# A change to a kernel

A Trainium2 kernel in Tile. Each change is traced through the code before it is run; then its result is given, and at the end why.

## The inputs

From the reference program:

~~~python
D_MODEL = 1024
BATCH = 1
SEQ = 1024
DEPTH = 1
D_MIX = D_MODEL
D_MLSTM = D_MIX // 2
D_SSM = D_MIX - D_MLSTM
MLSTM_HEADS = 4
MLSTM_DV = D_MLSTM // MLSTM_HEADS
MLSTM_DQK = MLSTM_DV // 2
MLSTM_CHUNK = 128
QK_CONV = 5
SSM_GROUP = 16
SSM_GROUPS = D_SSM // SSM_GROUP
SSM_STATE = 64
D_FF = 2816
N_SUB = 3
DEEP_ALPHA = (2.0 * DEPTH) ** 0.25
DEEP_BETA = (8.0 * DEPTH) ** -0.25
LN_EPS = 1e-5
F_BIAS_LO = 3.0
F_BIAS_HI = 6.0
LOG_STEP_MIN = math.log(1e-3)
LOG_STEP_MAX = math.log(1e-1)
Q_COLS = MLSTM_HEADS * MLSTM_DQK
K_COLS = MLSTM_HEADS * MLSTM_DQK
V_COLS = D_MLSTM
O_COLS = D_MLSTM
IG_COLS = 2 * MLSTM_HEADS
FG_COLS = 2 * MLSTM_HEADS
U_COLS = D_SSM
SPLIT_POINTS = (Q_COLS, Q_COLS + K_COLS, Q_COLS + K_COLS + V_COLS,
                Q_COLS + K_COLS + V_COLS + O_COLS,
                Q_COLS + K_COLS + V_COLS + O_COLS + IG_COLS,
                Q_COLS + K_COLS + V_COLS + O_COLS + IG_COLS + FG_COLS)
_first_inputs = setup_inputs
~~~

The reference program's inputs, by name, type and shape:

~~~text
x: float32 [1, 1024, 1024]
c: float32 [1, 1024]
w_ada: float32 [1, 1024, 9216]
b_ada: float32 [1, 9216]
ffn1_w_up: float32 [1, 1024, 5632]
ffn1_w_down: float32 [1, 2816, 1024]
ln1_g: float32 [1, 1024]
ln1_b: float32 [1, 1024]
w_in: float32 [1, 1024, 2064]
b_in: float32 [1, 2064]
qk_conv_w: float32 [1, 5, 512]
qk_conv_b: float32 [1, 512]
mlstm_norm_g: float32 [1, 512]
ssm_lam_re: float32 [1, 2, 32, 64]
ssm_lam_im: float32 [1, 2, 32, 64]
ssm_log_step: float32 [1, 2, 32]
ssm_b_re: float32 [1, 32, 64, 16]
ssm_b_im: float32 [1, 32, 64, 16]
ssm_c_re: float32 [1, 2, 32, 16, 64]
ssm_c_im: float32 [1, 2, 32, 16, 64]
ssm_d: float32 [1, 512]
ssm_glu_w: float32 [1, 512, 512]
ssm_glu_b: float32 [1, 512]
ssm_norm_g: float32 [1, 512]
w_out: float32 [1, 1024, 1024]
ln2_g: float32 [1, 1024]
ln2_b: float32 [1, 1024]
ffn2_w_up: float32 [1, 1024, 5632]
ffn2_w_down: float32 [1, 2816, 1024]
ln3_g: float32 [1, 1024]
ln3_b: float32 [1, 1024]
~~~

## The kernel

This version passes the check below. Parts that the changes do not touch are left out, as marked.

~~~python
import math
from contextlib import ExitStack
import concourse.bass as bass
import concourse.tile as tile
from concourse import mybir
F32 = mybir.dt.float32
F32R = mybir.dt.float32r
I32 = mybir.dt.int32
AF = mybir.ActivationFunctionType
OP = mybir.AluOpType
AX = mybir.AxisListType
PSUM = bass.MemoryType.PSUM
DRAM = bass.MemoryType.DRAM
D = 1024
S = 1024
KD = D // 128
HT = 512
FF = 2816
NF = FF // 128
ALPHA = 2.0 ** 0.25
EPS = 1e-5
LN_EPS_S = EPS / (ALPHA * ALPHA)
NPLAIN = {0: 3, 2: 3}
NSLOT = 99
VECS = (("c", 8), ("b_ada", 72), ("ln1_g", 8), ("ln1_b", 8), ("ln2_g", 8), ("ln2_b", 8), ("ln3_g", 8), ("ln3_b", 8),
        ("b_f", 9), ("conv_w", 20), ("conv_b", 4), ("mlstm_norm_g", 4), ("glu_bn", 8), ("ssm_d", 4),
        ("lam_re", 32), ("lam_im", 32), ("log_step", 32))
NTAIL = 4
AHEAD_SPLIT = 5
AHEAD_LOAD = 5
def mm3(nc, out, ah, al, bh, bl, first, last):
    nc.tensor.matmul(out, al, bh, start=first, stop=False)
    nc.tensor.matmul(out, ah, bl, start=False, stop=False)
    nc.tensor.matmul(out, ah, bh, start=False, stop=last)
class Slot:
    def __init__(self, K, name):
        self.K, self.name, self.live = K, name, False
    def __del__(self):
        if self.live:
            K, n = self.K, self.name
            K.slots -= 1
            K.empty.append(max(K.nc.ready.get(n, 0.0), K.nc.read.get(n, 0.0)))
class Ref:
    def __init__(self, ap, slot):
        self.ap, self.slot = ap, slot
    def __getitem__(self, i):
        return Ref(self.ap[i], self.slot)
    def __getattr__(self, name):
        a = getattr(self.ap, name)
        return (lambda *args, **kw: Ref(a(*args, **kw), self.slot)) if callable(a) else a
# ... lines 51 to 91 left out
    def __init__(self, clock, eng, real, other=None):
        self.clock, self.eng, self.real, self.other = clock, eng, real, other
    def __getattr__(self, name):
        def f(*args, **kw):
            op = Op(self.eng, self.real, name, args, kw)
            if self.other:
                op.alts = (Op(self.other.eng, self.other.real, name, args, kw),)
            self.clock.add(op)
        return f
SETS = {AF.Silu: 1, AF.Exp: 2, AF.Tanh: 2, AF.Ln: 3, AF.Gelu_apprx_tanh: 4, AF.Sigmoid: 5}
class Clock:
    def __init__(self, K, nc):
        self.K = K
        self.t = {e: 0.0 for e in "tvapd"}
        self.ready, self.read, self.by = {}, {}, {}
        self.fill, self.set = None, None
        self.tensor, self.vector = Engine(self, "t", nc.tensor), Engine(self, "v", nc.vector)
        self.scalar, self.gpsimd = Engine(self, "a", nc.scalar), Engine(self, "p", nc.gpsimd)
        self.sync = Engine(self, "d", nc.sync)
        self.any = Engine(self, "v", nc.vector, self.gpsimd)
    def taken(self, op):
        return sum(not x.live for x in op.slots)
    def when(self, op):
        n = self.taken(op)
        return max([self.known(op)] + self.K.empty[:n]) if n else self.known(op)
    def known(self, op):
        r = self.ready
        if op.eng == "d":
            return max([r.get(x, 0.0) for x in op.r] + [r.get(x, 0.0) for x in op.w if self.by.get(x) != "d"]
                       + [self.read.get(x, 0.0) for x in op.w])
        a = max([r.get(x, 0.0) for x in op.r | op.w if op.eng != "t" or self.by.get(x) != "t"] + [0.0])
        return max([a] + [self.read.get(x, 0.0) for x in op.w])
    def add(self, op):
        if self.fill is not None:
            self.fill.append(op)
        else:
            self.K.make_room(self.taken(op))
            self.put(op)
    def affine(self, out, x, scale, bias, quick=False):
        op = Op("a", self.scalar.real, "activation", (out, x, AF.Identity), {"bias": bias, "scale": scale})
        a = (out, x, scale, bias), {"op0": OP.mult, "op1": OP.add}
        op.alts = (Op("v", self.vector.real, "tensor_scalar", *a), Op("p", self.gpsimd.real, "tensor_scalar", *a))[:2 - quick]
        self.add(op)
    def scale(self, out, x, scale):
        op = Op("a", self.scalar.real, "activation", (out, x, AF.Copy), {"scale": scale})
        op.alts = (Op("v", self.vector.real, "tensor_scalar", (out, x, scale, None), {"op0": OP.mult}),)
        self.add(op)
    def copy(self, out, x):
        op = Op("a", self.scalar.real, "activation", (out, x, AF.Copy), {})
        op.alts = (Op("v", self.vector.real, "tensor_copy", (out, x), {}),)
        self.add(op)
    def pick(self, op):
        if op.alts:
            t, r = self.t, self.when(op)
            return min((op,) + op.alts, key=lambda o: max(t[o.eng], r) + o.cost)
        return op
    def put(self, op):
        op = self.pick(op)
        t, e = self.t, op.eng
        t0 = max(t[e], self.when(op), t["t"] - 1.0)
        t1 = t0 + op.cost
        if op.func and op.func != self.set:
            self.set = op.func
            t1 += 1.3
        t[e] = t1
        lat = 2.0 if e == "d" else 0.12
        for x in op.w:
            self.ready[x] = t1 + lat
            self.by[x] = e
        for x in op.r - op.w:
            self.read[x] = max(self.read.get(x, 0.0), t1 + lat)
        self.K.slots += self.taken(op)
        for x in op.slots:
            if not x.live:
                x.live = True
                self.K.empty.pop(0)
        op.emit()
class Job:
    def __init__(self, chunk, run, drain=(), pre=None):
        self.chunk, self.run, self.drain, self.pre = chunk, run, drain, pre
class Stream:
    def __init__(self, K):
        self.K, self.chunks, self.raws, self.ws, self.uses, self.nl, self.ns = K, [], {}, {}, {}, 0, 0
    def get(self, c):
        u = self.uses[c] = self.uses.get(c, 1) - 1
        return self.ws[c] if u else self.ws.pop(c)
    def add(self, src, n, uses=1):
        self.uses[len(self.chunks)] = uses
        def fn(c):
            self.ws[c] = self.split(self.raws.pop(c)[0], n)
        self.chunks.append(((src,), n, fn))
        return len(self.chunks) - 1
    def split(self, r, n=512):
        K = self.K
        wh, wl = K.S(dt=F32R), K.S(dt=F32R)
        K.nc.copy(wh[:, :n], r[:, :n])
        K.nc.any.tensor_tensor(wl[:, :n], r[:, :n], wh[:, :n].bitcast(F32), op=OP.subtract)
        return wh, wl
    def add_pair(self, a11, a12, a21, a22):
        K, V = self.K, self.K.nc.any
        t, c0 = {}, len(self.chunks)
        def new(n):
            t[n] = K.S()
            return t[n]
        def first(c):
            t["a11"], t["a12"], t["a21"], t["a22"] = self.raws.pop(c)
            V.tensor_tensor(new("s1"), t["a21"], t["a22"], op=OP.add)
            V.tensor_tensor(new("s2"), t["s1"], t["a11"], op=OP.subtract)
            V.tensor_tensor(t["a21"], t["a11"], t["a21"], op=OP.subtract)
            part("a11")(c)
        def second(c):
            V.tensor_tensor(new("s4"), t["a12"], t["s2"], op=OP.subtract)
            part("a12")(c)
        def part(n):
            def fn(c):
                self.ws[c] = self.split(t.pop(n))
            return fn
# ... lines 209 to 234 left out
    def add_gated(self, src, y, uses):
        def fn(c):
            r = self.raws.pop(c)[0]
            self.K.drain(("gate",))
            self.K.nc.any.tensor_tensor(r, r, self.K.gate[y], op=OP.mult)
            self.ws[c] = self.split(r)
        self.uses[len(self.chunks)] = uses
        self.chunks.append(((src,), 512, fn))
        return len(self.chunks) - 1
    def load(self, lim):
        while self.nl <= min(lim, len(self.chunks) - 1):
            srcs, n, _ = self.chunks[self.nl]
            if self.nl > self.ns and self.K.slots + len(srcs) > NSLOT - 1:
                break
            rs = []
            for src in srcs:
                r = self.K.S()
                self.K.nc.sync.dma_start(r[:, :n], src)
                rs.append(r)
            self.raws[self.nl] = rs
            self.nl += 1
    def ensure(self, c):
        while self.ns <= min(c + AHEAD_SPLIT, len(self.chunks) - 1):
            if self.ns > c and self.K.slots + SPARE > NSLOT:
                break
            self.load(self.ns)
            self.chunks[self.ns][2](self.ns)
            self.ns += 1
        self.load(c + AHEAD_SPLIT + AHEAD_LOAD)
LANES = {"startl": (3.5, 20), "startx": (3.5, 2), "start": (3.5, 2), "startw": (3.5, 2), "startm": (3.5, 2), "tm": (3.0, 4), "ln0": (3.5, 2), "ev": (3.5, 0), "ln1": (3.5, 3), "gate": (3.0, 4),
         "s50": (3.0, 6), "s51": (3.0, 8), "glu": (3.0, 8), "conv": (2.5, 6), "fin0": (2.5, 6), "fin1": (2.5, 6),
         "fin2": (2.5, 6), "fin3": (2.5, 6), "l0": (3.0, 8), "l1": (3.0, 8), "lv": (3.0, 10), "bg0": (2.0, 3), "bg": (2.0, 6)}
WINDOW = 24
U, Q = ("u0", "u1", "u2", "u3"), ("q2", "q3", "q0", "q1")
IN_ORDER = ([(x, h) for h in range(2) for x in U + ("g",)] + [(x, h) for x in Q for h in range(2)]
# ... lines 270 to 272 left out
NACT = 4
SPARE = 8
START_N = 1
START_A = 4
START_G = (0, 4), (4, 8)
class Lane:
    def __init__(self, margin, spare):
        self.gens, self.q, self.banks, self.margin, self.spare = [], [], {}, margin, spare
class Kern:
    def __init__(self, ctx, tc, I, O, phases=("ffn1", "mixer", "ffn2")):
# ... lines 283 to 285 left out
        per = ctx.enter_context(tc.tile_pool(name="per", bufs=1))
        self.sb = ctx.enter_context(tc.tile_pool(name="sb", bufs=1))
        self.ps = ctx.enter_context(tc.tile_pool(name="ps", bufs=1, space=PSUM))
        dr = ctx.enter_context(tc.tile_pool(name="dram", bufs=1, space=DRAM))
# ... lines 290 to 297 left out
        self.ident = per.tile([128, 128], F32, name="ident")
        self.meanw = per.tile([128, 128], F32, name="meanw")
        self.one = per.tile([128, 1], F32, name="one")
        self.vec = per.tile([128, sum(w for _, w in VECS)], F32, name="vec")
# ... lines 302 to 305 left out
        self.mods = per.tile([128, 72], F32, name="mods")
        self.cact = per.tile([128, KD], F32, name="cact")
        self.gcol = {j: per.tile([128, KD], F32, name=f"gcol{j}") for j in range(3)}
        self.Gp = {j: per.tile([128, KD], F32, name=f"Gp{j}") for j in range(3)}
        self.Bp = {j: per.tile([128, KD], F32, name=f"Bp{j}") for j in range(3)}
        self.r8 = per.tile([128, 32], F32, name="r8")
        self.gcols = per.tile([128, 8, 4, 2, 4], F32, name="gcols")
        self.dec = per.tile([128, 2, 2, 8], F32, name="dec")
        self.tiny = per
        self.Wd = dr.tile([8, 2, 128, 512], F32, name="Wd")
        self.Vd = dr.tile([8, 2, 128, 512], F32, name="Vd")
        self.Ed = dr.tile([8, 2, 128, 512], F32, name="Ed")
        self.Md = dr.tile([4, 8, 16, 8, 128], F32, name="Md")
        self.Xd = dr.tile([D, S], F32, name="Xd")
        self.Td = [dr.tile([7, 128, 512], F32, name=f"Td{i}") for i in range(NF // 2)]
        self.Hd = [dr.tile([128, S], F32, name=f"Hd{i}") for i in range(NF)]
        self.Ud = dr.tile([4, 8, 16, 8, 128], F32, name="Ud")
        self.Yd = dr.tile([4, 8, 16, 8, 128], F32, name="Yd")
        self.Mr = dr.tile([2, 4, S], F32, name="Mr")
        self.Wr = dr.tile([2, 4, S], F32, name="Wr")
        self.Dc = dr.tile([2, 4, 8], F32, name="Dc")
    def S(self, shape=(128, 512), dt=F32):
        t = self.sb.tile(list(shape), dt, name="s", tag="s", bufs=NSLOT)
        return Ref(t, Slot(self, t.tensor.name))
    def make_room(self, n):
        t0 = self.nc.t["t"]
        while n and self.slots + n > NSLOT:
            if not self.pump():
                self.idle(t0)
    def bank(self, hold=False):
        b = self.ps.tile([128, 512], F32, name="b", tag="b", bufs=8)
        n = b.tensor.name
        if self.filling is not None:
            self.filling.banks[n] = hold
        else:
            self.room(1)
            self.take(n)
        return b
    def free(self, *banks):
        for b in banks:
            n = b.tensor.name
            if self.filling is not None:
                self.filling.banks[n] = False
            else:
                self.give(n)
    def take(self, n):
        self.live.add(n)
        self.nc.ready[n] = self.freed.pop(0)
    def give(self, n):
        self.live.discard(n)
        self.freed.append(max(self.nc.ready.get(n, 0.0), self.nc.read.get(n, 0.0)))
    def idle(self, since):
        self.nc.t["t"] += 0.1
        assert self.nc.t["t"] < since + 500, "no lane can go on"
        if self.nc.t["t"] > max(t for e, t in self.nc.t.items() if e != "t"):
            self.tight = True
            self.pump()
            self.tight = False
    def room(self, n):
        t0 = self.nc.t["t"]
        while len(self.live) + n > 8:
            self.full = True
            if not self.pump():
                self.idle(t0)
            self.full = False
    def small(self, n, shape, bufs=2):
        return self.tiny.tile(list(shape), F32, name=n, tag=n, bufs=bufs)
    def later(self, lane, gen):
        if self.nc.fill is not None:
            self.nc.fill.append(lambda: self.lanes[lane].gens.append(gen))
        else:
            self.lanes[lane].gens.append(gen)
    def mark(self, key):
        if self.nc.fill is not None:
            self.nc.fill.append(lambda: self.flags.add(key))
        else:
            self.flags.add(key)
    def wait(self, *keys):
        while not all(k in self.flags for k in keys):
            yield
    def busy(self, *names):
        return any(self.lanes[n].gens or self.lanes[n].q for n in names)
    def refill(self, lane):
        nc = self.nc
        for _ in range(8):
            if len(lane.q) >= WINDOW or not lane.gens:
                return
            nc.fill, self.filling = [], lane
            try:
                next(lane.gens[0])
            except StopIteration:
                lane.gens.pop(0)
            got, nc.fill, self.filling = nc.fill, None, None
            lane.q.extend(got)
            self.settle(lane)
    def issue(self, lane, slack):
        nc, t = self.nc, self.nc.t
        r, w = set(), set()
        for i, op in enumerate(lane.q):
            if callable(op):
                if i == 0:
                    lane.q.pop(0)()
                    return True
                continue
            if not (op.w & r or op.w & w or op.r & w):
                e, when = nc.pick(op).eng, nc.when(op)
                new = [x for x in op.w if x in lane.banks and x not in self.live]
                if new:
                    if self.full or len(self.live) == 8:
                        when = 1e9
                    else:
                        when = max(when, self.freed[0])
                if e == "t":
                    ok = when <= t["t"] + slack / 4
                else:
                    ok = when <= max(t["t"], t[e]) + slack and t[e] <= t["t"] + lane.margin + (20 if e == "d" else 0)
                if ok and nc.taken(op):
                    ok = self.slots + nc.taken(op) <= NSLOT - (0 if self.tight else lane.spare)
                if ok:
                    lane.q.pop(i)
                    for x in new:
                        self.take(x)
                    nc.put(op)
                    self.settle(lane)
                    return True
            r |= op.r
            w |= op.w
        return False
    def settle(self, lane):
        for b in [b for b, hold in lane.banks.items() if not hold and b in self.live]:
            if not any(b in op.r or b in op.w for op in lane.q if not callable(op)):
                self.give(b)
                del lane.banks[b]
    def pump(self):
        done = False
        while self.issue_any():
            done = True
        return done
    def issue_any(self):
        for lane in self.lanes.values():
            self.refill(lane)
        return any(self.issue(lane, slack) for slack in (0.0, 0.2) for lane in self.lanes.values())
    def done(self, what):
        return what in self.flags if isinstance(what, tuple) else not self.busy(what)
    def drain(self, what):
        t0 = self.nc.t["t"]
        while not self.done(what):
            if not self.pump():
                self.idle(t0)
    def run_jobs(self):
        jobs, st = self.jobs, self.st
        np_ = 0
        for i, j in enumerate(jobs):
            while np_ < min(i + 3, len(jobs)):
                if np_ > i and not all(self.done(l) for l in jobs[np_].drain):
                    break
                for l in jobs[np_].drain:
                    self.drain(l)
                if jobs[np_].pre:
                    jobs[np_].pre()
                np_ += 1
            st.ensure(j.chunk)
            for _ in j.run():
                self.pump()
    def consts(self):
        nc, I = self.nc, self.I
        nc.sync.dma_start(self.vec, I["vecs"])
        nc.vector.memset(self.ident, 0.0)
        nc.gpsimd.affine_select(self.ident, self.ident, pattern=[[-1, 128]], compare_op=OP.not_equal,
                                fill=1.0, base=0, channel_multiplier=1)
        nc.vector.memset(self.meanw, 1.0 / D)
        nc.vector.memset(self.one, 1.0)
        nc.scalar.activation(self.cact, self.v["c"], AF.Silu)
    def ada_load(self, j, kd):
        r = []
        for h in range(2):
            w = self.S([128, 4, 128])
            self.nc.sync.dma_start(w, self.I["w_ada"][j, kd, :, 4 * h:4 * h + 4, :])
            r.append(w)
        return r
    def ada(self, js):
        nc = self.nc
        todo = [(j, kd) for j in js for kd in range(KD)]
        ld = [self.ada_load(*todo[0])]
        prev = None
        pa = {}
        def fin(j, kd, acc):
            self.colsum(pa[j][:, kd:kd + 1], acc, self.one)
            if kd == KD - 1:
                nc.vector.tensor_tensor(self.mods[:, j * 8:j * 8 + 8], pa[j][:, :8],
                                        self.v["b_ada"][:, j * 8:j * 8 + 8], op=OP.add)
                self.free(pa[j])
        for i, (j, kd) in enumerate(todo):
            if i + 1 < len(todo):
                ld.append(self.ada_load(*todo[i + 1]))
            w = ld.pop(0)
            if kd % 4 == 0:
                acc4 = self.S([128, 4, 128])
            acc = acc4[:, kd % 4]
            for kc in range(NACT):
                nc.scalar.activation(w[0][:, kc, :], w[0][:, kc, :], AF.Copy, scale=self.cact[:, kc:kc + 1])
            if NACT == 4:
                nc.any.tensor_tensor(w[0][:, 0:2], w[0][:, 0:2], w[0][:, 2:4], op=OP.add)
            prev_ = w[0][:, 0, :]
            for kc in range(NACT, KD):
                nc.vector.scalar_tensor_tensor(acc, w[kc // 4][:, kc % 4, :], self.cact[:, kc:kc + 1], prev_,
                                               op0=OP.mult, op1=OP.add)
                prev_ = acc
                if kc % 2:
                    yield
            nc.any.tensor_tensor(acc, acc, w[0][:, 1, :], op=OP.add)
            if kd == 0:
                pa[j] = self.bank(True)
            if prev:
                fin(*prev)
            prev = (j, kd, acc)
            yield
        yield
        yield
        fin(*prev)
    def mod(self, sub, which):
        j = 3 * sub + which
        return self.mods[:, j * 8:j * 8 + 8]
    def cols(self, sub, half_step):
        f = (0.5 if half_step else 1.0) / ALPHA
        self.nc.vector.tensor_scalar(self.gcol[sub], self.mod(sub, 2), f, f, op0=OP.mult, op1=OP.add)
    def affine(self, sub, g, b):
        V = self.nc.vector
        s1 = self.Gp[sub]
        V.tensor_scalar(s1, self.mod(sub, 1), 1.0, None, op0=OP.add)
        V.tensor_tensor(self.Bp[sub], s1, self.v[b], op=OP.mult)
        V.tensor_tensor(self.Bp[sub], self.Bp[sub], self.mod(sub, 0), op=OP.add)
        V.tensor_tensor(s1, s1, self.v[g], op=OP.mult)
    def colsum(self, out, x, w, start=True, stop=True):
        for c in range(0, 128, 32):
            self.nc.tensor.matmul(out[c:c + 32], x[:, c:c + 32], w, start=start, stop=stop)
    def split_m(self, m, k, h):
        self.Mh[k][h], self.Ml[k][h] = self.st.split(m)
    def rsqrt(self, y, v, t):
        V = self.nc.vector
        V.tensor_copy(t, v.bitcast(I32))
        V.tensor_scalar(t, t, -0.5, 1597463007.0, op0=OP.mult, op1=OP.add)
        V.tensor_copy(y.bitcast(I32), t)
        for _ in range(3):
            V.tensor_tensor(t, y, y, op=OP.mult)
            V.scalar_tensor_tensor(t, t, -0.5, v, op0=OP.mult, op1=OP.mult)
            V.scalar_tensor_tensor(y, t, 1.5, y, op0=OP.add, op1=OP.mult)
    def ln(self, h, g, b, sub, flag):
        nc = self.nc
        V, A, n = nc.vector, nc.any, HT
        R = [r[h] for r in self.R]
        gv, bv = self.v[g], self.v[b]
        yield from self.wait(("affine", sub))
        pm = self.bank(True)
        s0, s1 = self.S(), self.S()
        A.tensor_tensor(s0, R[0], R[1], op=OP.add)
        A.tensor_tensor(s1, R[2], R[3], op=OP.add)
        if flag is not None:
            yield from self.wait(flag)
            R = [r[h] for r in self.R]
        for k in range(4, KD, 2):
            A.tensor_tensor(s0, s0, R[k], op=OP.add)
            A.tensor_tensor(s1, s1, R[k + 1], op=OP.add)
        V.tensor_tensor(s0, s0, s1, op=OP.add)
        nc.tensor.matmul(pm, self.meanw, s0, start=True, stop=True)
        del s0, s1
        yield
        q = []
        for k in range(KD):
            V.tensor_tensor(R[k], R[k], pm, op=OP.subtract)
            sq = self.S()
            nc.scalar.activation(sq, R[k], AF.Square)
            if k < 2:
                q.append(sq)
            else:
                A.tensor_tensor(q[k % 2], q[k % 2], sq, op=OP.add)
            if k % 2:
                yield
        self.free(pm)
        pv = self.bank()
        nt = n // 128
        for t in range(nt):
            for e, x in enumerate(q):
                self.colsum(pv[:, t:t + 1], x[:, t * 128:(t + 1) * 128], self.meanw[:, :1], e == 0, e == len(q) - 1)
        del q, x, sq
        v = self.small("lnv", [128, 3, 4])
        V.tensor_scalar(v[:, 0], pv[:, :nt], LN_EPS_S, None, op0=OP.add)
        self.rsqrt(v[:, 1], v[:, 0], v[:, 2])
        yield
        pr = self.bank(True)
        for t in range(nt):
            nc.tensor.transpose(pr[:, t * 128:(t + 1) * 128], v[:, 1, t:t + 1].to_broadcast([128, 128]), self.ident)
        yield
        for k in range(KD):
            V.tensor_tensor(R[k], R[k], pr, op=OP.mult)
            m = self.S()
            nc.affine(m, R[k], self.Gp[sub][:, k:k + 1], self.Bp[sub][:, k:k + 1])
            self.split_m(m, k, h)
            del m
            if k % 2:
                yield
        self.free(pr)
        self.mark(("m", sub, h))
        for k in range(KD):
            nc.affine(R[k], R[k], gv[:, k:k + 1], bv[:, k:k + 1])
            if sub in (1, 2):
                nc.sync.dma_start(self.Xd[k * 128:(k + 1) * 128, h * HT:(h + 1) * HT], R[k])
            R[k] = self.R[k][h] = None
            if k % 2:
                yield
    def up_jobs(self, w_up, f0, n, sub, skip=0, afirst=0, drains=((), ()), halves=(0, 1)):
        nc, st = self.nc, self.st
        order = [(i, u, h) for i in range(n) for u in range(2) for h in halves]
        if afirst:
            pre = [(i, u) for i in range(afirst) for u in range(2)]
            order = [(i, u, h) for h in range(2) for i, u in pre] + order[4 * afirst:]
        order = [o for o in order if 2 * o[0] + o[1] >= skip]
        idx, seen = {}, set()
        def job(i, u, h, cs):
            def run():
                pt = self.bank()
                ws = [st.get(c) for c in cs]
                for k in range(KD):
                    wh, wl = ws[k // 4]
                    c = slice((k % 4) * 128, (k % 4 + 1) * 128)
                    mm3(nc, pt, wh[:, c], wl[:, c], self.Mh[k][h], self.Ml[k][h], k == 0, k == KD - 1)
                    if k % 2 and k < KD - 1:
                        yield
                self.up_out(i, u, h, pt, sub)
                self.free(pt)
                yield
            return run
        for i, u, h in order:
            if (i, u) not in idx:
                idx[i, u] = [st.add(w_up[f0 + i, u, :, 4 * x:4 * x + 4].rearrange("p k m -> p (k m)"), 512, len(halves))
                             for x in range(2)]
            d = drains[h] if h not in seen else ()
            seen.add(h)
            self.jobs.append(Job(idx[i, u][1], job(i, u, h, idx[i, u]), d))
    def up_out(self, i, u, h, pt, sub, bias=None):
        nc = self.nc
        if u == 0:
            self.sg[i, h] = self.S()
            if bias is None:
                nc.scalar.activation(self.sg[i, h], pt, AF.Silu)
            else:
                nc.scalar.activation(self.sg[i, h], pt, AF.Silu, bias=bias)
        else:
            x = self.sg.pop((i, h))
            if bias is None:
                nc.vector.tensor_tensor(x, x, pt, op=OP.mult)
            else:
                nc.vector.scalar_tensor_tensor(x, pt, bias, x, op0=OP.add, op1=OP.mult)
            self.hidden(sub, i, h, x)
    def hidden(self, sub, f, h, x):
        nc, V = self.nc, self.nc.any
        if f >= 2 * self.npair[sub]:
            nc.sync.dma_start(self.Hd[f][:, h * HT:(h + 1) * HT], x)
            return
        hx, i = self.hx, f // 2
        hx[f, h] = x
        def put(p, x):
            nc.sync.dma_start(self.Td[i][p - 1], x)
        if h == 1:
            put(2 if f % 2 else 1, x)
        elif f % 2:
            put(3, x)
        if not all((2 * i + y, z) in hx for y in range(2) for z in range(2)):
            return
        b12, b11, b22, b21 = (hx.pop((2 * i + y, z)) for y in range(2) for z in range(2))
        t1, t2, t4 = (self.S() for _ in range(3))
        V.tensor_tensor(t1, b12, b11, op=OP.subtract)
        put(5, t1)
        V.tensor_tensor(t2, b22, t1, op=OP.subtract)
        put(6, t2)
        V.tensor_tensor(b12, b22, b12, op=OP.subtract)
        put(7, b12)
        V.tensor_tensor(t4, b21, t2, op=OP.subtract)
        put(4, t4)
    def tokens_mix(self, sub):
        nc = self.nc
        V = nc.any
        yield from self.wait(("m", sub, 0), ("m", sub, 1))
        T = self.T = [[None] * 4 for _ in range(4)]
        for k in range(4):
            x = []
            for kk, h in ((k, 0), (k + 4, 0), (k, 1), (k + 4, 1)):
                x.append(self.S())
                V.tensor_tensor(x[-1], self.Mh[kk][h].bitcast(F32), self.Ml[kk][h].bitcast(F32), op=OP.add)
            b11, b21, b12, b22 = x
            V.tensor_tensor(b11, b12, b11, op=OP.subtract)
            V.tensor_tensor(b12, b22, b12, op=OP.subtract)
            V.tensor_tensor(b22, b22, b11, op=OP.subtract)
            V.tensor_tensor(b21, b21, b22, op=OP.subtract)
            for j, i in enumerate((0, 3, 2, 1)):
                T[j][k] = self.st.split(x[i])
            yield
        self.mark(("t", sub))
    def pair_jobs(self, w_up, f, sub):
        nc, st = self.nc, self.st
        V = nc.vector
        cs = st.add_pair(*(w_up[f, u, :, 4 * y:4 * y + 4].rearrange("p k m -> p (k m)") for u in range(2) for y in range(2)))
        x = {}
        mix, block = {2: 1, 3: 2, 4: 3, 5: 0}, {0: (0, 0), 1: (4, 0), 6: (4, 1)}
        def right(p, k):
            if p in mix:
                return self.T[mix[p]][k]
            k0, h = block[p]
            return self.Mh[k0 + k][h], self.Ml[k0 + k][h]
        def drop(p, k):
            if p in mix:
                self.T[mix[p]][k] = None
            else:
                k0, h = block[p]
                self.Mh[k0 + k][h] = self.Ml[k0 + k][h] = None
        def plus(o, i, b):
            V.tensor_tensor(x[o], x[i], b, op=OP.add)
        def hidden(g, u, h):
            g = x.pop(g)
            nc.any.tensor_tensor(g, g, x.pop(u), op=OP.mult)
            self.hidden(sub, f, h, g)
        def out(p, b):
            if p in (0, 1, 3, 4, 5):
                x[p] = self.S()
            if p == 0:
                nc.copy(x[0], b)
            elif p == 1:
                plus(1, 0, b)
                nc.scalar.activation(x[1], x[1], AF.Silu)
            elif p == 2:
                plus(0, 0, b)
            elif p == 3:
                plus(3, 0, b)
            elif p == 4:
                plus(4, 3, b)
                hidden(1, 4, 0)
            elif p == 5:
                nc.copy(x[5], b)
                nc.any.tensor_tensor(x[0], x[0], x[5], op=OP.add)
                nc.any.tensor_tensor(x[3], x[3], x.pop(5), op=OP.add)
            else:
                plus(0, 0, b)
                nc.scalar.activation(x[0], x[0], AF.Silu)
                hidden(0, 3, 1)
# ... lines 750 to 774 left out
        def pre(i, halves, later):
            def f():
                for hh in halves:
                    th, tl = self.S(dt=F32R), self.S(dt=F32R)
                    src = x(i, hh, hh not in later)
                    nc.copy(th, src)
                    nc.any.tensor_tensor(tl, src, th.bitcast(F32), op=OP.subtract)
                    hsp[i, hh] = (th, tl)
            return f
# ... lines 784 to 812 left out
    def evacuate(self, sub, units, banks, after, pi):
        for k, h in units:
            self.add_to(sub, k, h, banks[k, h])
            self.free(banks[k, h])
            yield
        if after:
            after(pi)
    MID = (([(k, 0) for k in range(6)], ((0, 384), (384, 768))),
           ([(6, 0), (7, 0), (0, 1), (1, 1), (2, 1), (3, 1)], ((768, 1024), (0, 512))),
           ([(k, 1) for k in range(4, 8)], ((512, 1024),)))
    END = (([(k, 0) for k in range(8)], ((0, 512), (512, 1024))),
           ([(k, 1) for k in range(6)], ((0, 384), (384, 768))),
           ([(6, 1), (7, 1)], ((768, 1024),)))
    QUARTERS = tuple(([(k, h) for k in range(4 * q, 4 * q + 4)], ((512 * q, 512 * q + 512),))
                     for h in range(2) for q in range(2))
    def post(self, sub, g, b, nxt):
        def after(pi):
            if pi == 0:
                self.later("ln0", self.ln(0, g, b, nxt, None))
            elif pi == 1:
                self.later("ln1", self.ln(1, g, b, nxt, ("end", sub)))
            else:
                self.mark(("end", sub))
        return after
# ... lines 837 to 849 left out
    def drop_m(self):
        self.Mh, self.Ml = ([[None, None] for _ in range(KD)] for _ in range(2))
        self.T = None
    def reach(self, flag, then=None):
        def run():
            self.flags.add(flag)
            if then:
                then()
            yield
        return run
    def product_jobs(self, w, n, sub, src, post):
        nc, st = self.nc, self.st
        V = nc.vector
# ... lines 863 to 917 left out
    def fetch(self, src, k, h):
        self.R[k][h] = self.S()
        self.nc.sync.dma_start(self.R[k][h], src[k * 128:(k + 1) * 128, h * HT:(h + 1) * HT])
    def add_to(self, sub, k, h, x, cs=slice(0, HT)):
        r = self.R[k][h][:, cs]
        self.nc.vector.scalar_tensor_tensor(r, x, self.gcol[sub][:, k:k + 1], r, op0=OP.mult, op1=OP.add)
# ... lines 924 to 944 left out
        def load(i, h):
            hc[i, h] = st.add(self.Hd[i][:, h * HT:(h + 1) * HT], 512, 4)
            if h == 0:
                for y in range(2):
                    wc[i, y] = st.add_gated(w[i * 128:(i + 1) * 128, 512 * y:512 * y + 512], y, S // 128)
            return len(st.chunks) - 1
# ... lines 951 to 971 left out
    def end_ln(self, t, banks):
        nc = self.nc
        V, A = nc.vector, nc.any
# ... lines 975 to 991 left out
    PIECES = ((0, 0), (0, 1), (1, 0))
# ... lines 993 to 997 left out
            def run():
                wh, wl = self.ws0.pop(k)
                for i in range(len(self.PIECES)):
                    for h in range(2):
                        if k == 0:
                            banks[i, h] = self.bank()
                        mm3(nc, banks[i, h], wh[:, i], wl[:, i], *self.x0[k, h], k == 0, k == KD - 1)
                        yield
                del self.x0[k, 0], self.x0[k, 1]
                if k == KD - 1:
                    self.later("ev", self.start_out(banks))
# ... lines 1009 to 1033 left out
    def start_mods(self):
        nc = self.nc
        V = nc.vector
        cpad = self.S([128, KD, 32])
        nc.gpsimd.memset(cpad, 0.0)
        V.tensor_copy(cpad[:, :, 0], self.cact)
        todo = [(1, [k]) for k in range(KD)] + [(0, list(range(KD))[slice(*x)]) for x in START_G]
# ... lines 1041 to 1080 left out
    def start_x(self):
        for k in range(KD):
            yield from self.wait(("raw", k))
            for h in range(2):
                self.x0[k, h] = self.st.split(self.xs[k][h])
            self.mark(("s", k))
            yield
    def start_w(self):
        nc = self.nc
        for k in range(KD):
            yield from self.wait(("g", 1, k))
            r, g = self.raw[k], self.g0[k]
            wh, wl = self.ws0[k] = self.S([128, 3, 128], F32R), self.S([128, 3, 128], F32R)
            nc.scale(wh, r, g)
            nc.vector.scalar_tensor_tensor(wl, r, g, wh.bitcast(F32), op0=OP.mult, op1=OP.subtract)
            del r, wh, wl
            self.mark(("w", k))
            yield
# ... lines 1099 to 1123 left out
    def start_out(self, banks):
        nc = self.nc
        yield from self.wait(("bias",))
        for i, (f, u) in enumerate(self.PIECES):
            for h in range(2):
                self.up_out(f, u, h, banks[i, h], 0, self.bias0[:, i:i + 1])
                self.free(banks[i, h])
                yield
        self.mark(("pieces",))
    def s5_gen(self):
        nc, I = self.nc, self.I
        V, P = nc.vector, nc.gpsimd
        G = 32
        pk = [self.S([128, 16, G]) for _ in range(2)]
        free = [pk[i][:, j] for i in range(2) for j in range(16)]
        def t():
            return free.pop(0)
        lr, li, ls, dcol = self.v["lam_re"], self.v["lam_im"], self.v["log_step"], self.v["ssm_d"]
        eye = t()[:, :16]
        def load_bc(q):
            bc = self.S([128, 4, 8, 16])
            gs = slice(q * 8, (q + 1) * 8)
            for d in range(2):
                for c, n in enumerate(("b_re", "b_im")):
                    nc.sync.dma_start(bc[d * 64:(d + 1) * 64, c], I[n][:, gs])
            for c, n in enumerate(("c_re", "c_im")):
                nc.sync.dma_start(bc[:, 2 + c], I[n][:, gs])
            return bc
# ... lines 1152 to 1154 left out
        def exp(out, x):
# ... lines 1156 to 1167 left out
            V.tensor_scalar(a2, a2, 1.0, None, op0=OP.add)
            V.tensor_scalar(a1.bitcast(I32), a1.bitcast(I32), 23, None, op0=OP.logical_shift_left)
            V.tensor_tensor(out, a2, a1, op=OP.mult)
        exp(step, ls)
        yield
        lrs = t()
        V.tensor_tensor(lrs, lr, step, op=OP.mult)
        exp(mag, lrs)
        yield
        V.tensor_tensor(a0, li, step, op=OP.mult)
# ... lines 1178 to 1181 left out
        r2, b0, b1 = t(), t(), t()
        bi = t().bitcast(I32)
        V.tensor_scalar(bi, a1.bitcast(I32), 1, None, op0=OP.bitwise_and)
        V.tensor_copy(b0, bi)
        V.tensor_scalar(bi, a1.bitcast(I32), 2, None, op0=OP.bitwise_and)
        V.tensor_copy(b1, bi)
        V.tensor_scalar(b1, b1, -1.0, 1.0, op0=OP.mult, op1=OP.add)
        yield
        V.tensor_tensor(r2, a0, a0, op=OP.mult)
# ... lines 1191 to 1194 left out
        V.tensor_tensor(a2, a2, r2, op=OP.mult)
        V.tensor_tensor(a2, a2, a0, op=OP.mult)
        V.tensor_tensor(a2, a2, a0, op=OP.add)
# ... lines 1198 to 1202 left out
        V.tensor_tensor(a1, a3, a2, op=OP.subtract)
        V.tensor_tensor(a1, a1, b0, op=OP.mult)
        V.tensor_tensor(sn, a2, a1, op=OP.add)
        V.tensor_tensor(sn, sn, b1, op=OP.mult)
        V.tensor_tensor(cs, a3, a1, op=OP.subtract)
        V.tensor_scalar(b0, b0, -2.0, 1.0, op0=OP.mult, op1=OP.add)
        V.tensor_tensor(b1, b1, b0, op=OP.mult)
        V.tensor_tensor(cs, cs, b1, op=OP.mult)
        yield
        abr, abi, cfr, cfi = t(), t(), t(), t()
        V.tensor_tensor(abr, mag, cs, op=OP.mult)
        V.tensor_tensor(abi, mag, sn, op=OP.mult)
        V.tensor_scalar(a0, abr, -1.0, None, op0=OP.add)
        V.tensor_tensor(a1, lr, lr, op=OP.mult)
        V.tensor_tensor(a2, li, li, op=OP.mult)
        V.tensor_tensor(a1, a1, a2, op=OP.add)
        V.reciprocal(a3, a1)
        V.tensor_tensor(a1, a0, lr, op=OP.mult)
        V.tensor_tensor(a2, abi, li, op=OP.mult)
        V.tensor_tensor(a1, a1, a2, op=OP.add)
        V.tensor_tensor(cfr, a1, a3, op=OP.mult)
        V.tensor_tensor(a1, abi, lr, op=OP.mult)
        V.tensor_tensor(a2, a0, li, op=OP.mult)
        V.tensor_tensor(a1, a1, a2, op=OP.subtract)
        V.tensor_tensor(cfi, a1, a3, op=OP.mult)
        yield
        def cmul(orr, oi, xr, xi, yr, yi, p, q):
            V.tensor_tensor(p, xr, yr, op=OP.mult)
            V.tensor_tensor(q, xi, yi, op=OP.mult)
            V.tensor_tensor(orr, p, q, op=OP.subtract)
            V.tensor_tensor(p, xr, yi, op=OP.mult)
            V.tensor_tensor(q, xi, yr, op=OP.mult)
            V.tensor_tensor(oi, p, q, op=OP.add)
# ... lines 1236 to 1238 left out
        def renorm(xr, xi):
            V.tensor_tensor(a0, xr, xr, op=OP.mult)
            V.tensor_tensor(a1, xi, xi, op=OP.mult)
            V.tensor_tensor(a0, a0, a1, op=OP.add)
            V.tensor_scalar(a0, a0, -0.5, 1.5, op0=OP.mult, op1=OP.add)
            V.tensor_tensor(xr, xr, a0, op=OP.mult)
            V.tensor_tensor(xi, xi, a0, op=OP.mult)
# ... lines 1246 to 1254 left out
        V.tensor_tensor(a0, mag, mag, op=OP.mult)
        V.tensor_tensor(a0, a0, a0, op=OP.mult)
        V.tensor_tensor(self.r8, a0, a0, op=OP.mult)
        cfur, cfui = t(), t()
        V.tensor_tensor(a0, cfr, ur, op=OP.mult)
        V.tensor_tensor(a1, cfi, ui, op=OP.mult)
        V.tensor_tensor(cfur, a0, a1, op=OP.add)
        V.tensor_tensor(a0, cfi, ur, op=OP.mult)
        V.tensor_tensor(a1, cfr, ui, op=OP.mult)
        V.tensor_tensor(cfui, a0, a1, op=OP.subtract)
# ... lines 1265 to 1328 left out
                    def bcs(x):
                        return x[:, ls_].unsqueeze(2).to_broadcast([128, 2, 10, 16])
                    def bcj(x):
                        return x[:, gs].unsqueeze(3).to_broadcast([128, 2, 10, 16])
# ... lines 1333 to 1360 left out
                def vb(x):
                    return x[:, ls_].unsqueeze(2).to_broadcast([128, 4, 8, 16])
                def vj(x):
                    return x[:, gs].unsqueeze(3).to_broadcast([128, 4, 8, 16])
# ... lines 1365 to 1408 left out
            def A(c):
                return ea[:, c, gs].unsqueeze(3).to_broadcast([128, 4, 8, 16])
            def B(c):
                return eb[c][:, gs].unsqueeze(2).to_broadcast([128, 4, 8, 16])
# ... lines 1413 to 1422 left out
    def bc_ap(self, t, off, ap):
        return bass.AP(tensor=t.tensor, offset=t.offset + off, ap=ap)
    def in_jobs(self, drains):
        nc, I, st = self.nc, self.I, self.st
        V, P = nc.vector, nc.gpsimd
# ... lines 1428 to 1462 left out
            def run():
                pt = self.bank()
                ws = [st.get(c) for c in cs]
                for k in range(KD):
                    wh, wl = ws[k // 4]
                    c = slice((k % 4) * 128, (k % 4 + 1) * 128)
                    mm3(nc, pt, wh[:, c], wl[:, c], self.Mh[k][h], self.Ml[k][h], k == 0, k == KD - 1)
                    if k % 2 and k < KD - 1:
                        yield
                f_out(i, h, pt)
                self.free(pt)
                yield
# ... lines 1475 to 1505 left out
        def drop(h):
            def run():
                for m in self.Mh + self.Ml:
                    m[h] = None
                yield
            return run
# ... lines 1512 to 1528 left out
    def conv(self, x, i):
        V = self.nc.vector
        cw = self.v["conv_w"][:, 5 * i:5 * i + 5]
        for h in range(2):
# ... lines 1533 to 1539 left out
            if i >= 2:
                yield
                self.nc.gpsimd.tensor_scalar(y, y, 0.125, None, op0=OP.mult)
            self.qk[i, h] = y
            yield
    def gates(self):
        nc = self.nc
        V = nc.vector
        NR = 36
        RW = (slice(0, 4), slice(32, 36))
# ... lines 1550 to 1575 left out
        def sl(d, c):
            lo = (c % 4) * 128
            return slice(lo, lo + 128) if d == 0 else slice(lo + 127, lo - 1 if lo else None, -1)
# ... lines 1579 to 1604 left out
        V.tensor_tensor(dc, mm, me, op=OP.subtract)
# ... lines 1606 to 1612 left out
        def ch(x):
            return x.rearrange("p (c t) -> p c t", c=4)
        def cols_of(x, q, h):
            pb = self.bank()
            for c in range(4):
                nc.tensor.transpose(pb[:, c * NR:(c + 1) * NR], x[:, c * 128:(c + 1) * 128], self.ident[:NR, :NR])
            pv = pb[:, :4 * NR].rearrange("p (c r) -> p c r", c=4)
            for d in range(2):
                nc.scalar.activation(self.gcols[:, 4 * h:4 * h + 4, q, d, :], pv[:, :, 32 * d:32 * d + 4], AF.Copy)
# ... lines 1622 to 1650 left out
    def s5_mix(self, par):
        nc = self.nc
        V, P, A = nc.vector, nc.gpsimd, nc.any
        def gx(x):
            return x.rearrange("p (g c) -> p g c", g=4)
        def load(src):
            t = self.S()
            nc.sync.dma_start(t, src)
            return t
        def loads(b):
            ct, g4 = b // 2, 4 * (b % 2)
            u = self.S([128, 4, 128])
            nc.sync.dma_start(u, self.Ud[ct].rearrange("j h g c -> (j h) g c")[:, g4:g4 + 4, :])
            v = [load(self.Vd[b, c]) for c in range(2)]
            e = [load(self.Ed[b, c]) for c in range(2)]
            return u, v, e
        def loads2(b):
            ct, g4 = b // 2, 4 * (b % 2)
            w = [load(self.Wd[b, c]) for c in range(2)]
            mt = self.S([128, 4, 128])
            nc.sync.dma_start(mt, self.Md[ct].rearrange("j h g x -> (j h) g x")[:, g4:g4 + 4, :])
            return w, mt
        def zmm(u, v):
            z = [self.bank(True), self.bank(True)]
            for g in range(4):
                for c in range(2):
                    nc.tensor.matmul(z[c][:, g * 128:(g + 1) * 128], v[c][:, g * 128:(g + 1) * 128], u[:, g, :],
                                     start=True, stop=True)
            return z
# ... lines 1680 to 1749 left out
    def glu(self):
        nc, I = self.nc, self.I
        V, P = nc.vector, nc.gpsimd
# ... lines 1753 to 1824 left out
    def tok(self, c):
        return c // 4, slice((c % 4) * 128, (c % 4 + 1) * 128)
    def mlstm(self):
        nc = self.nc
        V, P = nc.vector, nc.gpsimd
# ... lines 1830 to 1842 left out
        def load_m(c):
            r = []
            for d in range(2):
                mr = self.S([128, 4, 128])
                nc.sync.dma_start(mr, self.bc_ap(self.Mr, d * 4 * S + c * 128, [[0, 128], [S, 4], [1, 128]]))
                r.append(mr)
            return r
# ... lines 1850 to 1886 left out
    def direction(self, d):
        nc = self.nc
        V, P = nc.vector, nc.gpsimd
        qk, gc, dec = self.qk, self.gcols, self.dec
        C = self.S([128, 2, 129])
# ... lines 1892 to 1958 left out
    def finalize(self, c):
        nc = self.nc
        V = nc.vector
# ... lines 1962 to 1966 left out
        V.scalar_tensor_tensor(x, o, 1.0, x, op0=OP.add, op1=OP.mult)
# ... lines 1968 to 1985 left out
    def rows(self, i, h, last):
        x = self.mixed[i][h]
        if last:
            self.mixed[i][h] = None
        return x
    def mixer(self):
        nc, I = self.nc, self.I
        self.mixed = [None] * KD
        for x in range(2):
            self.later(f"s5{x}", self.s5_mix(x))
        self.later("glu", self.glu())
        self.in_jobs(((("m", 1, 0),), (("m", 1, 1),)))
        lanes = ("glu",), ("lv", "l0", "l1", "fin0", "fin1", "fin2", "fin3")
        for n, first in enumerate((4, 0) if S5_FIRST else (0, 4)):
            self.down_jobs(I["w_out"], range(first, first + 4), lambda i, hh, last, f=first: self.rows(f + i, hh, last), 1,
                           self.END if n else self.QUARTERS, lanes[first == 0],
                           self.post(1, "ln2_g", "ln2_b", 2) if n else None, None if n else lambda k, h: self.fetch(self.Xd, k, h))
# ... lines 2003 to 2038 left out
def pack(inp):
    import numpy as np
    z = {k: np.asarray(v) for k, v in inp.items()}
    C = np.ascontiguousarray
    def col(v):
        return C(v.reshape(-1, 128).T)
    def up(w):
        return C(w.reshape(KD, 128, 2, NF, 128).transpose(3, 2, 1, 0, 4))
# ... lines 2047 to 2051 left out
    def lanes(v):
        return C(v.transpose(0, 2, 1).reshape(128, 32))
# ... lines 2054 to 2085 left out
def emit(nc, tc, I, O, **kw):
    with ExitStack() as ctx:
        Kern(ctx, tc, I, O, **kw).run()
def kernel(**inputs):
# ... lines 2090 to 2094 left out
    I = {k[3:]: nc.dram_tensor(k, list(v.shape), mybir.dt.from_np(v.dtype), kind="ExternalInput").ap()
         for k, v in arrays.items()}
    O = {"out": nc.dram_tensor("out", [S, D], F32, kind="ExternalOutput").ap()}
# ... lines 2098 to 2102 left out
~~~

## The check

Each version is built for the chip and then run in the instruction-level simulator with its race detector on. The run must end, and the outputs must be finite and agree with the reference within bounds. A version can fail by a data race, a semaphore race, a deadlock, NaN or inf, wrong values, a read of memory that it has not written, or a refusal by the build. The simulator fills memory that was never written with NaN and refuses most reads of bytes that still belong to an earlier tile. Tile gives a tile its slot at its first write; tiles of one tag take their slots in the order in which the code first writes them, while other ready work may be reordered; a deadlock over slots is found when the kernel is built.

## Change 1, to the kernel above

~~~diff
--- before.py
+++ after.py
@@ -543,9 +543,7 @@
         self.Mh[k][h], self.Ml[k][h] = self.st.split(m)
     def rsqrt(self, y, v, t):
         V = self.nc.vector
-        V.tensor_copy(t, v.bitcast(I32))
-        V.tensor_scalar(t, t, -0.5, 1597463007.0, op0=OP.mult, op1=OP.add)
-        V.tensor_copy(y.bitcast(I32), t)
+        V.tensor_scalar(y.bitcast(I32), v.bitcast(I32), -0.5, 1597463007.0, op0=OP.mult, op1=OP.add)
         for _ in range(3):
             V.tensor_tensor(t, y, y, op=OP.mult)
             V.scalar_tensor_tensor(t, t, -0.5, v, op0=OP.mult, op1=OP.mult)
~~~

### Trace

1. There is one hunk, in `rsqrt`. Three Vector instructions go: `tensor_copy(t, v.bitcast(I32))`, the fp32 `tensor_scalar(t, t, -0.5, 1597463007.0, ...)`, and `tensor_copy(y.bitcast(I32), t)`. One comes in: `V.tensor_scalar(y.bitcast(I32), v.bitcast(I32), -0.5, 1597463007.0, op0=OP.mult, op1=OP.add)`. It touches the caller's y, v and t. No pool tag, bank, explicit semaphore, shape or loop count changes.

2. Operands in the printed caller. `ln` makes `v = self.small("lnv", [128, 3, 4])` and calls `self.rsqrt(v[:, 1], v[:, 0], v[:, 2])`. Each of the three is [128, 4] fp32, 16 bytes per partition, at offsets 16, 0 and 32 within a 48-byte row. The bitcast to I32 keeps the element size, so the shape stays [128, 4] and every start stays a multiple of 4. Input bytes 0..15 and output bytes 16..31 do not overlap, so a two-port mode splitting the work in halves cannot overwrite unread source.

3. Who writes the input? `V.tensor_scalar(v[:, 0], pv[:, :nt], LN_EPS_S, None, op0=OP.add)` with nt = 512 // 128 = 4 fills all four columns. The new instruction reads exactly those.

4. t has lost its first writer. Is it read unwritten? First trip: `V.tensor_tensor(t, y, y, op=OP.mult)` writes all of t from y. Then `scalar_tensor_tensor(t, t, -0.5, v, ...)` reads t, and the next writes y. Trips two and three begin with the same full write of t. No read of t precedes a write. y is written in full by the new instruction before `t = y*y`.

5. Does the arithmetic treat integers as before? The old path converts the int32 bits to fp32, multiplies by -0.5, adds the constant, and converts to int32 on the copy out. The Trainium skill's VectorE page gives FP32 internal compute with integer operands converted, exact only below 2^24, and its page on scalar operands says an immediate is fp32 whatever the other scalar's dtype. So -0.5 is not truncated to an integer, and the same conversion, multiply, add and conversion occur inside one instruction.

6. Size check. For v = 1.0 the bits are 1065353216. Half is 532676608, and 1597463007 - 532676608 = 1064786399, which as a float is near 0.966. In fp32, integers near 1e9 are spaced 64 apart, so the rounding moves the seed by some tens of bit steps, which is about 1e-5 relative. That is the same loss the old path had, since t was fp32. Three Newton trips shrink an initial 3.4% error to about 0.2%, then below 1e-5, then to fp32 rounding. Even a different rounding mode in the final conversion would vanish.

7. Could raw-bit mode engage because both tensors are I32? That mode belongs to the bitwise and logical shift operations. Here the ops are `OP.mult` and `OP.add`, so the stream converters run. The kernel's I32 `tensor_scalar` lines use `bitwise_and` and `logical_shift_left`, which show that int32 in and out is an accepted form, but they do not exercise arithmetic with a fractional immediate. The Trainium skill states no dtype ban for it; acceptance by the builder remains a residual uncertainty.

8. Ordering. The new instruction reads v right after a Vector write and is followed by a Vector read of y. The skill warns that same-engine read after write is not safe on the drain alone. These are tile accesses through access patterns, so the dependencies v→y and y→t are tracked and given waits. The removed waits covered only v→t→t→y, and all three links left with their instructions.

9. Slots and scheduling. In `ln` the tile's first write is still the `LN_EPS_S` line, so slot order for "lnv" with bufs=2 holds. The Clock sees fewer ops and may shift other lanes slightly. `taken` and `slots` do not change, because `small` makes no Slot. `end_ln` is partly left out, so whether and how it calls `rsqrt` is not visible.

10. Weighing. No race, bank, slot or unwritten read was found. The riskiest new access is the int32-to-int32 arithmetic `tensor_scalar`. It is closed by fp32 internal conversion and fp32 immediates, with three Newton trips absorbing conversion rounding. The forecast is a pass, with the small remaining risk in operand acceptance or integer handling.

Verdict before the run: it passes the check (chance of passing: 88 in 100).

### Result

The version passed the check.

## Why change 1 passed

A near version was refused by the build:

~~~text
AssertionError: tensor_scalar on nc.gpsimd: op0=pow and op1=bypass must each be one of bypass, add, subtract, mult, max, min, is_equal, is_gt, is_ge, is_le, is_lt, the Pool engine's TENSOR_SCALAR op set (neuron-cc: NCC_IXCG966 "Instruction engine check failed (Pool)"; a bit-vector op pair is a Vector-engine-only form there, NCC_IBIR766). not_equal and the bit-vector ops run on nc.vector.tensor_scalar; divide, pow, mod and abs_max on neither engine's tensor_scalar
  line 447, in <genexpr>: return any(self.issue(lane, slack) for slack in (0.0, 0.2) for lane in self.lanes.values())
  line 428, in issue: nc.put(op)
  line 168, in put: op.emit()
[cut]
~~~

From that version to this one:

~~~diff
--- before.py
+++ after.py
@@ -544,6 +544,6 @@
     def rsqrt(self, y, v, t):
         V = self.nc.vector
-        self.nc.gpsimd.tensor_scalar(y, v, -0.5, None, op0=OP.pow)
-        for _ in range(1):
+        V.tensor_scalar(y.bitcast(I32), v.bitcast(I32), -0.5, 1597463007.0, op0=OP.mult, op1=OP.add)
+        for _ in range(3):
             V.tensor_tensor(t, y, y, op=OP.mult)
             V.scalar_tensor_tensor(t, t, -0.5, v, op0=OP.mult, op1=OP.mult)
~~~

The easiest place to break was the single instruction `V.tensor_scalar(y.bitcast(I32), v.bitcast(I32), -0.5, 1597463007.0, op0=OP.mult, op1=OP.add)`. It must be a form the build accepts, and it must still treat the float bits as a number.

The near version's line was `self.nc.gpsimd.tensor_scalar(y, v, -0.5, None, op0=OP.pow)`. The message refuses `op0=pow` outside the Pool op set and says pow is on neither engine's `tensor_scalar`. Here the same slot uses only `mult` and `add` on Vector, and the run shows that int32 operands with a fractional immediate are accepted.

The values hold because the skill pages give VectorE fp32 compute, conversion of integer operands and fp32 immediates. The removed `tensor_copy` pair did the same conversions through an fp32 `t`. For 1.0 the result is about 1064786399, a seed near 0.966.

The seed is 3.4% low, so `for _ in range(3)` matters: about 0.17%, then about 4e-6, then fp32 rounding. The near version's `range(1)` would have left about 0.17% on this seed (not run).

`t` needs no earlier writer, since `V.tensor_tensor(t, y, y, op=OP.mult)` fills it before any read. Input and output are separate 16-byte runs, `v[:, 0]` and `v[:, 1]`.

On a chip. No chip run of this version is shown, and a pass in the simulator leaves that open.

The trace in hindsight. The forecast was right. Steps 5 and 6 decided it: conversion to fp32, fp32 immediates, and three Newton trips that absorb the rounding of the seed. Step 4 rightly closed the lost first writer of `t`. The recount agrees: 532676608, 1064786399, seed about 0.966, spacing 64 near 1e9, offsets 16, 0 and 32 in a 48-byte row. Step 7 left acceptance by the builder open, and the run settles it for this form. Step 9 noted that `end_ln` is partly left out; no conclusion rested on it. Step 8 relied on tracked tile dependencies to order v to y to t, and the run with its race detector reported nothing.

To carry over. When conversion copies are folded into one arithmetic `tensor_scalar` on int32 views, check that the op pair is in the engine's set, that the engine converts integers to fp32 and keeps the immediate fractional, that the scratch tile is still written before its first read, and that enough Newton trips remain for the seed's error.
